# A change to a kernel

A Trainium2 kernel in raw Bass. Each change is traced through the code before it is run; then its result is given, and at the end why.

## The inputs

From the reference program:

~~~python
D_MODEL = 1024
BATCH = 1
SEQ = 256
DEPTH = 2
GRID_W = 64
CTX_LEN = 256
HEAD_DIM = 64
ROPE_THETA = 10000.0
Q_BLOCK = 128
MLA_HEADS = 8
MLA_Q_RANK = 256
MLA_KV_RANK = 128
MLA_NOPE = 64
MLA_ROPE = 32
MLA_V = 64
SWA_HEADS = 8
SWA_KV_HEADS = 2
SWA_GROUP = SWA_HEADS // SWA_KV_HEADS
WINDOW = 128
DIFF_HEADS = D_MODEL // (2 * HEAD_DIM)
D_FF = 2816
ALPHA = (2 * DEPTH) ** 0.25
BETA = (8 * DEPTH) ** -0.25
LN_EPS = 1e-5
RMS_EPS = 1e-6
NEG_INF = -1e30
N_EVEN = (DEPTH + 1) // 2
N_ODD = DEPTH // 2
EVEN_Q_SIZES = (MLA_Q_RANK, SWA_HEADS * HEAD_DIM)
EVEN_KV_SIZES = (MLA_KV_RANK, MLA_ROPE, SWA_KV_HEADS * HEAD_DIM, SWA_KV_HEADS * HEAD_DIM)
EVEN_Q_COLS = sum(EVEN_Q_SIZES)
EVEN_IN = EVEN_Q_COLS + sum(EVEN_KV_SIZES)
EVEN_OUT = MLA_HEADS * MLA_V + SWA_HEADS * HEAD_DIM
DIFF_QK_COLS = DIFF_HEADS * 2 * HEAD_DIM
ODD_IN = 3 * DIFF_QK_COLS
ODD_OUT = DIFF_HEADS * 2 * HEAD_DIM
DEPTH_2 = 1
D_MIX = 2 * D_MODEL
D_SSD = D_MIX // 2
D_SC = D_MIX - D_SSD
CHUNK = 128
def setup_inputs(seed=0):
    out = dict(first_inputs(seed))
    for name, value in second_inputs(seed + 1).items():
        if name != "x":
            out[name + "_2"] = value
    return out
def setup_inputs(seed=0):
    import zlib
    import numpy as np
    out = dict(_drawn_inputs(seed))
    spreads = {}
    factors = {'b_mod': 4.126,
     'ffn_conv_b': 6.977,
     'mla_q_norm': 8.0,
     'mla_w_qb': 3.184,
     'mla_kv_norm': 8.0,
     'swa_sink': 8.0,
     'diff_lam_q1': 3.116,
     'diff_lam_k2': 5.614,
     'diff_subln_g': 35.689,
     'sc_norm_2': 3.288,
     'norm_ffn_2': 2.896,
     'router_group_b_2': 33.216,
     'router_expert_b_2': 3.875,
     'norm_final_2': 22.785}
    for name, (base, spread) in spreads.items():
        noise = np.random.default_rng([zlib.crc32(name.encode()), seed]).standard_normal(out[name].shape)
        drawn = base * np.exp(spread * noise) if base else spread * noise
        out[name] = __import__('jax').numpy.asarray(drawn.astype(out[name].dtype))
    for name, factor in factors.items():
        out[name] = (out[name] * factor).astype(out[name].dtype)
    return out
~~~

## The kernel

This version passes the check below. Parts that the changes do not touch are left out, as marked.

~~~python
import math
from contextlib import ExitStack, nullcontext
import numpy as np
import concourse.bass as bass
from concourse import mybir
F32 = mybir.dt.float32
F32R = mybir.dt.float32r
ALU = mybir.AluOpType
ACT = mybir.ActivationFunctionType
AX = mybir.AxisListType
D = 1024
F = 2816
NF = F // 128
S = 256
NT = 272
# ... lines 16 to 24 left out
ARENA = 16800
# ... lines 26 to 29 left out
    at, n = {}, 0
# ... lines 31 to 39 left out
        at[name] = (n, cols)
# ... lines 41 to 43 left out
    at, n = {}, 0
# ... lines 45 to 50 left out
        at[name] = (n, cols)
        n += cols
    return at, n
def rope_table(dim):
    row = np.repeat(np.arange(S // 64), 64).astype(np.float32)
# ... lines 56 to 72 left out
    at, n = const_layout()
# ... lines 74 to 120 left out
    for half in range(2):
# ... lines 122 to 139 left out
    for half in range(2):
# ... lines 141 to 154 left out
        i, half = divmod(key[2], 2)
# ... lines 156 to 175 left out
        l, half, j = key[1:]
# ... lines 177 to 188 left out
        half, i = key[1:]
# ... lines 190 to 198 left out
    at, n = vec_layout()
# ... lines 200 to 236 left out
        self.engine, self.count = engine, {}
    def up(self, name, *key):
        signal = name.split(".")[0]
        assert self.home.setdefault(signal, self.engine) == self.engine, name
        n = self.count[signal] = self.count.get(signal, 0) + 1
        assert self.value.setdefault((name,) + key, n) == n, (name, key)
        return (self.final[signal] if self.final else None), 1
    def at(self, name, *key):
        if not self.final:
            return None, 1
        return self.final[name.split(".")[0]], self.value[(name,) + key]
class Banks:
    def __init__(self):
        self.of = {}
# ... lines 251 to 254 left out
        self.of[key] = self.order.pop(0)
        return self.of[key], self.freed.get(self.of[key])
    def give(self, bank, *mark):
        self.order.append(bank)
        self.freed[bank] = mark
# ... lines 260 to 267 left out
def build(nc, wts, xin, meta, vecs, conds, csts, out):
# ... lines 269 to 272 left out
    with ExitStack() as ctx:
        sb = lambda name, shape: ctx.enter_context(nc.sbuf_tensor(name, shape, F32))
        sem = lambda name: ctx.enter_context(nc.semaphore(name))
        ring = sb("ring", [128, SLOTS * SLOT])
        X = sb("X", [128, 8, 512])
# ... lines 278 to 291 left out
        small = sb("small", [128, 256])
        MT = sb("MT", [128, 128])
        cond = sb("cond", [128, 114])
        flag = ctx.enter_context(nc.sbuf_tensor("flag", [128, 1], mybir.dt.int32))
        ps = ctx.enter_context(nc.psum_tensor("ps", [128, 8, 512], F32))
# ... lines 297 to 299 left out
        VEC, CST, XIN, META, COND = (s_v, 16), (s_c, 16), (s_x, 16), (s_m, 16), (s_cd, 16)
        marks, banks, over_banks = Marks(), Banks(), Banks()
        up, at = marks.up, marks.at
        def V(name, i=0, n=1):
            return vec[:, vat[name][0] + i:vat[name][0] + i + n]
        def C(name, n=None):
            return cst[:, cat[name][0]:cat[name][0] + (n or cat[name][1])]
        def B(*key):
            return ps[:, banks.of[key], :]
        def bank(e, *key):
            b, freed = banks.take(*key)
            if freed:
                e.wait_ge(*at(*freed))
            return b
        ident = C("ident")
        EPS5, EPS6 = C("eps5"), C("eps6")
        top = [0]
        def area(*shape):
            n = int(np.prod(shape))
            a = arena[:, top[0]:top[0] + n]
            top[0] += n
            assert top[0] <= ARENA, top[0]
            if len(shape) == 1:
                return a
            if len(shape) == 2:
                return a.rearrange("p (a b) -> p a b", a=shape[0])
            return a.rearrange("p (a b c) -> p a b c", a=shape[0], b=shape[1])
# ... lines 327 to 414 left out
        def act_mod(e, l, c):
# ... lines 416 to 418 left out
            if half:
# ... lines 420 to 422 left out
                e.activation(mrow[:, :], B("mod", l, i)[0:4, :], ACT.Copy).then_inc(*up("mrow", l, i))
# ... lines 424 to 443 left out
        def dve_fold(e, tag, l, sc, sh, gname, bname, lg):
            e.wait_ge(*modulation(l, sc // 8))
            e.wait_ge(*modulation(l, sh // 8))
            for s in range(2):
                e.tensor_tensor(fold[:, s, :], V(f"{gname}{lg}", 0, 8), modv[l][:, sc:sc + 8, s], ALU.mult)
                e.tensor_tensor(fold[:, 4 + s, :], V(f"{bname}{lg}", 0, 8), modv[l][:, sc:sc + 8, s],
                                ALU.mult).then_inc(*up("fold.shift", tag, s))
                e.wait_ge(*at("fold.shift", tag, s))
                e.tensor_tensor(fold[:, 2 + s, :], fold[:, 4 + s, :], modv[l][:, sh:sh + 8, s], ALU.add)
            e.tensor_scalar(lnc[:, 0, :], V(f"{gname}{lg}", 0, 8), ALPHA, None, ALU.mult)
# ... lines 454 to 484 stand in the diff
            e.wait_ge(*at("fold", tag))
            for j in range(8):
                hb = N.HB[:, j % 3, :]
                e.wait_ge(*at("scaled", tag, j))
                if j >= 3:
                    e.wait_ge(*at("norm_low", tag, j - 3))
                for s, a, z in halves(n):
                    if not (s and j % 2):
                        t = e.activation(hb[:, a:z], N.T8[:, j, a:z], ACT.Identity, scale=fold[:, s, j:j + 1],
                                         bias=fold[:, 2 + s, j:j + 1])
                t.then_inc(*up("input", tag, j))
                if n == 512 and j % 2:
                    e.wait_ge(*at("scaled.ctx", tag, j))
                e.wait_ge(*at("input", tag, j))
                e.activation(H[0][:, j, :], hb, ACT.Copy).then_inc(*up("norm_high", tag, j))
# ... lines 500 to 517 stand in the diff
            if n == 512:
# ... lines 519 to 525 stand in the diff
                            e.wait_ge(*at("norm_low", tag, j - 3))
                        e.tensor_scalar(N.HB[:, j % 3, 256:512], N.T8[:, j, 256:512], fold[:, 1, j:j + 1],
                                        fold[:, 3, j:j + 1], ALU.mult, ALU.add).then_inc(*up("scaled.ctx", tag, j))
                if j:
                    i = j - 1
                    e.wait_ge(*at("norm_high", tag, i))
# ... lines 532 to 539 stand in the diff
                width = plan[c][1] // nk
                for m in range(mt_per):
                    j = i * mt_per + m
                    b = bank(e, "out", key, j)
                    for k in range(nk):
                        if j == 0:
                            e.wait_ge(*at(*arrive(k)))
                        t = mm3(e, ps[:, b, 0:n], w, slice(width * k + 128 * m, width * k + 128 * m + 128),
# ... lines 548 to 563 stand in the diff
            for i in range(8 // mt_per):
                c = index[key + (i,)]
                dve_low(e, c)
                for m in range(mt_per):
                    j = i * mt_per + m
                    e.wait_ge(*(at("used", c) if m == mt_per - 1 else at("tile", *key, j)))
                    if j == 0:
# ... lines 571 to 581 stand in the diff
        def ffn_parts(n):
            h2 = lambda a: PARTS[:, a * HALF * 512:a * HALF * 512 + HALF * n].rearrange("p (a b) -> p a b", a=HALF)
            return h2(0), h2(1)
        class Ffn:
            def __init__(self, l, n, arrive, tag):
                area(2 * HALF * 512)
                self.l, self.n, self.arrive, self.tag = l, n, arrive, tag
                self.T, self.SG = area(3, n), area(3, n)
        def pe_ffn(e, F_):
            l, n = F_.l, F_.n
# ... lines 592 to 610 left out
        def act_ffn(e, F_, put_off):
            l, n = F_.l, F_.n
            H2 = ffn_parts(n)
            for half in range(2):
                for i in range(HALF):
# ... lines 616 to 622 left out
                    e.activation(F_.T[:, z, :], B("gate", l, f)[:, 0:n], ACT.Identity, scale=V(f"cw{l}", 22 + f),
                                 bias=V(f"cb{l}", f)).then_inc(*up("middle", l, f))
# ... lines 625 to 627 left out
                    e.activation(F_.SG[:, z, :], F_.T[:, z, :], ACT.Silu).then_inc(*up("silu", l, f))
                    e.wait_ge(*at("gated", l, f))
                    if half and i == 0:
                        e.wait_ge(*at("used", index["down", l, 0, 7]))
                    e.activation(H2[0][:, i, :], F_.SG[:, z, :], ACT.Copy).then_inc(*up("part_high", l, f))
                    if put_off:
                        put_off.pop(0)()
                    if l == 0:
                        act_mod(e, 1, f)
# ... lines 637 to 643 stand in the diff
            nh = n // 256
            for half in range(2):
                for i in range(HALF):
                    f = HALF * half + i
# ... lines 648 to 650 left out
                    t3 = F_.T[:, z, :].rearrange("p (s t) -> p s t", s=nh)
                    dve_low(e, c)
                    e.wait_ge(*at("middle", l, f))
                    e.scalar_tensor_tensor(out=t3[:, :, 1:256], in0=g3[:, :, 0:255], scalar=V(f"cw{l}", f),
# ... lines 655 to 660 left out
                    e.tensor_tensor(F_.SG[:, z, :], F_.SG[:, z, :], B("up", l, f)[:, 0:n],
                                    ALU.mult).then_inc(*up("gated", l, f))
                    e.wait_ge(*at("part_high", l, f))
                    e.tensor_tensor(H2[1][:, i, :], F_.SG[:, z, :], H2[0][:, i, :].bitcast(F32),
                                    ALU.subtract).then_inc(*up("part_low", l, f))
# ... lines 666 to 683 left out
        def dve_rope(e, key, dst, rows, cos, sin, TMP):
# ... lines 685 to 695 left out
            e.tensor_tensor(dst[0:rows, 0:256], dst[0:rows, 0:256], tm, ALU.add).then_inc(*up("rope", *key))
# ... lines 697 to 701 left out
        QA, SQ, RS, HT = area(2, 512), area(2, 512), area(512), area(3, 512)
        top[0] = early
# ... lines 704 to 708 left out
        top[0] = 0
        N00 = Norm("n00", 512)
        top[0] = 0
        F0 = Ffn(0, 512, "n00", "n01")
        top[0] = ARENA - 16 * 512
        N01 = Norm("n01", 512)
        top[0] = 0
        Kd, Vd = area(8, 512), area(4, 1024)
        Qd = X[:, :, 256:512]
        TMPD = area(2, 512)
        PD, PAD, PTD = area(2, 2, 512), area(3, 2, 512), area(2, 4, 256)
        P3 = (PD[:, 0, :, :], PD[:, 1, :, :], TMPD)
        SQ1 = area(256)
        OD = parts(8, 256)
        lm, sg = small[:, 96:104], small[:, 104:105]
        top[0] = ARENA - 16 * 256
        N10 = Norm("n10", 256)
        XL = X[:, :, 0:256]
# ... lines 727 to 734 stand in the diff
                pe_mod(e, 0, c)
            pe_mod_end(e)
            c = index["abin", 0]
            w = weights(e, c)
# ... lines 739 to 778 left out
        def act_keep(e, dst, m, name, done, n=512):
            e.wait_ge(*done)
            e.activation(dst, B(*name)[0:m, 0:n], ACT.Copy).then_inc(*up(*name))
# ... lines 782 to 788 left out
        def act_rms(e, name, n, src):
            for m in range(n):
                e.wait_ge(*(at(name, m) if n > 1 else at(name)))
                e.activation(SQ[:, m, :], src(m), ACT.Square).then_inc(*up("squares", name, m))
            e.wait_ge(*at("sums", name))
            e.activation(RS[:, :], B("sums", name), ACT.Sqrt, bias=EPS6, scale=1.0).then_inc(*up("root", name))
            e.wait_ge(*at("unit", name, n - 1))
        def dve_rms(e, name, n, src, gname, dst):
            e.wait_ge(*at("root", name))
            e.reciprocal(RS[:, :], RS[:, :]).then_inc(*up("unit.inverse", name))
            e.wait_ge(*at("unit.inverse", name))
            for m in range(n):
                e.scalar_tensor_tensor(out=dst(m), in0=src(m), scalar=V(gname, m), in1=RS[:, :], op0=ALU.mult,
                                       op1=ALU.mult).then_inc(*up("unit", name, m))
# ... lines 803 to 1055 left out
        def act_scores(e, run, j, job):
# ... lines 1057 to 1061 left out
            for qt in range(2):
# ... lines 1063 to 1068 left out
                e.activation(PA3[z][qt][:, 0:nk], B("scores", run, j, qt)[:, 0:nk], ACT.Exp,
                             bias=nm[:, c0 + qt:c0 + qt + 1], scale=sc,
                             accum_out=sm[:, c0 + qt:c0 + qt + 1]).then_inc(*up("exp", run, j, qt))
            if kind == "swa":
                for qt in range(2):
                    e.activation(es[:, c0 + qt:c0 + qt + 1], V("sink", h), ACT.Exp, bias=nm[:, c0 + qt:c0 + qt + 1],
                                 scale=1.0).then_inc(*up("exp", run, j, 2 + qt))
# ... lines 1076 to 1112 left out
        def pe_values(e, run, j, job):
            kind, h, lat = job
            r, ot, first, second = job_of(job)
# ... lines 1116 to 1126 left out
        def act_values(e, run, j, job):
            r, ot, first, second = job_of(job)
# ... lines 1129 to 1133 left out
        def dve_values(e, run, j, job):
            r, ot, first, second = job_of(job)
# ... lines 1136 to 1257 left out
        def act_diff(e):
# ... lines 1259 to 1269 left out
            e.activation(SQ1[0:8, :], B("head_sums")[0:8, 0:256], ACT.Sqrt, bias=EPS6[0:8, :],
                         scale=1.0).then_inc(*up("root.head"))
# ... lines 1272 to 1294 left out
                e.scalar_tensor_tensor(out=Qd[:, h, :], in0=Qd[:, h, :], scalar=sg, in1=B("spread", h)[:, 0:256],
                                       op0=ALU.mult, op1=ALU.mult).then_inc(*up("od_unit", h))
# ... lines 1297 to 1315 left out
        def act_diff_scores(e, j):
            c0, z = 4 * (j % 3), j % 3
            e.wait_ge(*at("diff_max.shift", j))
            for qt in range(2):
                for a in range(2):
# ... lines 1321 to 1325 left out
                    e.activation(P3[z][:, qt, :] if a else PAD[:, z, qt, :], B("diff_scores", j, i), ACT.Exp,
                                 bias=nm[:, c0 + i:c0 + i + 1], scale=0.125,
                                 accum_out=sm[:, c0 + i:c0 + i + 1]).then_inc(*up("diff_exp", j, i))
        def dve_diff_scale(e, j):
# ... lines 1330 to 1332 left out
            e.reciprocal(rv[:, cols], sm[:, cols]).then_inc(*up("diff_weighed.share", j, 0))
# ... lines 1334 to 1365 left out
        def pe_head_sum(e, h):
            e.wait_ge(*at("diff_exp.square", h))
# ... lines 1368 to 1371 left out
        def act_diff_values(e, h):
# ... lines 1373 to 1375 left out
            e.activation(SQ1, Qd[:, h, :], ACT.Square).then_inc(*up("diff_exp.square", h))
        YP = parts(16, NT)
        top[0] = 0
        ZS, XC, YC, XD = area(8, NT), area(16, NT), area(8, NT), area(3, 1024)
        CBm, EE = area(4, 656), area(3, 656)
        dtr, dab, dtl, dtt, dA, aex = (area(48) for _ in range(6))
        bias6 = area(96)
# ... lines 1383 to 1385 left out
        SG2 = spare[:, 1360:1648].rearrange("p (a b) -> p a b", a=2)
        YS = XC[:, 8:16, :]
        sc_root = spare[:, 1648:1648 + NT]
        sd_root = ZS[:, 7, :]
# ... lines 1390 to 1408 stand in the diff
            for k in range(8):
                e.wait_ge(*at("normed", arrive, k))
                t = e.matmul(ps[0:n, b, 0:NT], V(w, n * k, n), UB8[arrive][:, k, :], start=k == 0, stop=k == 7)
            t.then_inc(*up("tokens", tag))
            banks.give(b, "token.row", tag)
            b = bank(e, "tokens.turned", tag)
            e.wait_ge(*at("token.row", tag))
            for c in range(3):
                o, m = TOFF[c], TLEN[c]
                t = e.transpose(ps[0:m, b, n * c:n * c + n], row[0:n, o:o + m], ident[0:n, 0:n])
            t.then_inc(*up("tokens.turned", tag))
            banks.give(b, "token.sum", tag)
        def dve_token_row(e, tag, n, row):
            e.wait_ge(*at("tokens", tag))
            e.wait_ge(*at("normed", "mix" if tag == "dt" else "ffn", 7))
            e.tensor_copy(row[0:n, :], B("tokens", tag)[0:n, 0:NT]).then_inc(*up("token.row", tag))
# ... lines 1425 to 1435 left out
        def pe_win(e):
            bank(e, "stat", "mix")
            for j in range(8):
                pe_stat(e, "mix", j, ZS)
            for i in range(12):
                c = index["win", i]
                weights(e, c)
                for m in range(2):
                    f = 2 * i + m
                    pe_win_tile(e, c, m, ("win", f))
                    banks.give(banks.of["win", f], *(("gate_z", f) if f < 8 else ("conv_x", f - 8, 2)))
                if i == 1:
                    pe_by_token(e, "dt", "wdt", 16, sc_root, "mix")
        def act_win(e):
# ... lines 1450 to 1456 stand in the diff
            for i in range(12):
                act_high(e, index["win", i])
                for f in (2 * i - 2, 2 * i - 1):
# ... lines 1460 to 1463 left out
        def act_win_tile(e, f):
            if f < 8:
                e.wait_ge(*win_done(f))
                e.activation(ZS[:, f, :], B("win", f)[:, 0:NT], ACT.Silu).then_inc(*up("gate_z", f))
# ... lines 1468 to 1473 left out
            e.activation(CV[:, z, :], B("win", f)[:, 0:NT], ACT.Identity, scale=V("scw", 48 + x),
                         bias=V("scb", x)).then_inc(*up("conv_tap", x))
            e.wait_ge(*at("conv_x", x, 2))
            e.activation(XC[:, x, :], CV[:, z, :], ACT.Silu).then_inc(*up("xc", x))
        def dve_win_tile(e, f):
# ... lines 1479 to 1483 left out
            for i, a in enumerate((2, 1, 0)):
                sft = 3 - a
                if i:
                    e.wait_ge(*at("conv_x", x, i - 1))
# ... lines 1488 to 1497 stand in the diff
                                ALU.subtract).then_inc(*up("u_low", j))
            for i in range(12):
                dve_low(e, index["win", i])
# ... lines 1501 to 1505 left out
        def act_time(e):
# ... lines 1507 to 1509 left out
            e.activation(dab, dab, ACT.Exp, scale=-1.0).then_inc(*up("time", 1))
            e.activation(aex[:, 0:16], V("alog", 0, 16), ACT.Exp)
            e.wait_ge(*at("time", 1))
            e.activation(dtl, dab, ACT.Ln, bias=1.0, scale=1.0).then_inc(*up("time", 2))
# ... lines 1514 to 1529 left out
        def act_sc_tile(e, f):
            x, part = divmod(f, 3)
            if part == 1:
# ... lines 1533 to 1535 left out
                e.activation(CG[:, x % 2, :], B("win", 24 + f)[:, 0:NT], ACT.Copy).then_inc(*up("sc_gate", x))
            elif part == 2:
                e.wait_ge(*at("sc_out", x, 4))
                e.activation(CG[:, x % 2, :], YC[:, x, :], ACT.Square).then_inc(*up("sc_square", x))
# ... lines 1540 to 1569 left out
        def act_sc_root(e, first, last):
# ... lines 1571 to 1573 left out
            e.activation(sc_root[0:16, :], B("sc_sum", first)[0:16, 0:NT], ACT.Sqrt, bias=EPS6[0:16, :],
                         scale=1.0).then_inc(*up("root.sc", first))
# ... lines 1576 to 1665 left out
        def act_head_decay(e, h):
# ... lines 1667 to 1674 left out
            e.activation(EE[:, z, 400:528], b[:, 144:272], ACT.Exp, bias=bc(5, 128),
                         scale=1.0).then_inc(*up("head_exp.far", h))
# ... lines 1677 to 1815 left out
        def act_last_tiles(e):
# ... lines 1817 to 1819 left out
            e.activation(sd_root[0:4, :], B("group_sums")[0:4, 0:NT], ACT.Sqrt, bias=EPS6[0:4, :],
                         scale=1.0).then_inc(*up("root.group"))
# ... lines 1822 to 1826 left out
        def pe_wout(e):
            bank(e, "stat", "ffn")
            for half in (1, 0):
                for i in range(4):
# ... lines 1831 to 1847 left out
                    if half:
                        b = bank(e, "spread.group", i)
                        e.wait_ge(*at("inverse.group"))
                        e.matmul(ps[:, b, 0:NT], ident[0:4, i:i + 1].to_broadcast([4, 128]), sd_root[0:4, :], start=True,
                                 stop=True).then_inc(*up("spread.group", i))
# ... lines 1853 to 1858 left out
        def act_wout(e):
            for half in (1, 0):
                for i in range(4):
                    act_high(e, index["wout", half, i])
                    if half:
                        if i == 0:
                            act_last_tiles(e)
                        for x in (2 * i, 2 * i + 1):
                            e.wait_ge(*at("ys_unit", x))
                            e.activation(YP[0][:, x, :], YS[:, x, :], ACT.Copy).then_inc(*up("ys_high", x))
                    else:
                        for j in (2 * i, 2 * i + 1):
                            e.wait_ge(*at("mixed", 0, j))
                            e.activation(ZS[:, j, :], R[:, j, :], ACT.Square).then_inc(*up("stat_square_act", "ffn", j))
        def dve_wout(e):
            for half in (1, 0):
                for i in range(4):
# ... lines 1876 to 1884 left out
                    if half:
                        e.wait_ge(*at("spread.group", i))
                        for x in (2 * i, 2 * i + 1):
# ... lines 1888 to 1891 left out
                            e.tensor_tensor(YP[1][:, x, :], YS[:, x, :], YP[0][:, x, :].bitcast(F32),
                                            ALU.subtract).then_inc(*up("ys_low", x))
        top[0] = 0
# ... lines 1895 to 1902 left out
        UM = area(8, NT)
        RSTD = area(NT)
        SGE = area(2, 512)
        CNT, CW = area(16), area(16)
        lg, comb, hot, pr = area(3, 20), area(3, 4, 4), area(3, 3, 4), area(3, 4, 4)
        sel, ew, col = area(3, 4), area(3, 4), area(8, 3)
        gm, m1, m2, ex, gs, w1, w2 = (col[:, i, :] for i in range(7))
        gh, h1, h2 = (hot[:, i, :, :] for i in range(3))
        UB8 = {"mix": UB, "ffn": UM}
        over_g = arena[:, 0:4 * NT].rearrange("p (a b) -> p a b", a=4)
        over_c = arena[:, 4 * NT:5 * NT]
        over_s = arena[:, 5 * NT:5 * NT + 12]
        top[0] = 0
# ... lines 1916 to 1921 stand in the diff
            e.tensor_tensor(h, src, over(m), ALU.is_equal).then_inc(*up("route", name, 1))
            e.wait_ge(*at("route", name, 1))
            e.tensor_tensor(h, h, C("rank").unsqueeze(1).to_broadcast([128, 3, 4]), ALU.mult).then_inc(*up("route", name, 2))
            e.wait_ge(*at("route", name, 2))
            e.tensor_reduce(col[:, 7, :], h, AX.X, ALU.max).then_inc(*up("route", name, 3))
# ... lines 1927 to 1929 left out
        def dve_route(e):
            e.memset(lg.rearrange("p a b -> p (a b)"), 0.0).then_inc(*up("route", "zero"))
            e.wait_ge(*at("route", "zero"))
            e.wait_ge(*at("tokens.turned", "ffn"))
            for c in range(3):
                n = TLEN[c]
                t = e.tensor_tensor(lg[0:n, c, :], B("tokens.turned", "ffn")[0:n, 20 * c:20 * c + 20], V("rb", 0, 20)[0:n, :], ALU.add)
            t.then_inc(*up("token.sum", "ffn"))
            e.wait_ge(*at("token.sum", "ffn"))
# ... lines 1939 to 1941 left out
            e.tensor_tensor(ew, gl, over(gm), ALU.subtract).then_inc(*up("route", "group_gap"))
# ... lines 1943 to 1946 left out
            e.tensor_reduce(sel, pr.rearrange("p c g e -> p c e g"), AX.X, ALU.add).then_inc(*up("route", "logits"))
# ... lines 1948 to 1952 left out
            e.tensor_tensor(ex, m2, m1, ALU.subtract).then_inc(*up("route", "gap"))
            e.wait_ge(*at("route_exp.group"))
            e.tensor_reduce(gs, ew, AX.X, ALU.add).then_inc(*up("route", "group_sum"))
# ... lines 1956 to 1959 left out
            e.reciprocal(w1, w1).then_inc(*up("route", "w1"))
# ... lines 1961 to 1964 left out
            e.tensor_tensor(h1, h1, over(w1), ALU.mult).then_inc(*up("route", "scaled"))
            e.wait_ge(*at("route", "scaled"))
# ... lines 1967 to 2077 left out
        def pe_expert_out(e, x):
            z, y = x % 2, x // 4
            bs = [banks.of["ey", y, n] if x % 4 else bank(e, "ey", y, n) for n in range(2)]
            for i in range(2):
# ... lines 2082 to 2085 left out
                for k in range(2 * i, 2 * i + 2):
                    hs = slice(128 * k, 128 * k + 128)
                    first, last = x % 4 == k == 0, x % 4 == k == 3
# ... lines 2089 to 2271 left out
        def dve_over(e):
# ... lines 2273 to 2284 left out
            for x in range(NE):
                e.wait_ge(*at("over_out.spread", x))
                e.tensor_copy(over_c, O("spread", x)[:, 0:NT]).then_inc(*up("over_added.cols", x))
# ... lines 2288 to 2295 left out
                for j in range(8):
                    e.wait_ge(*at("over_out", x, j))
                    e.tensor_tensor(R[:, j, :], R[:, j, :], O("ed", x, j)[:, 0:NT], ALU.add).then_inc(*up("over_added", x, j))
# ... lines 2299 to 2313 left out
        def tensor_program(e):
# ... lines 2315 to 2325 left out
            pe_norm(e, N11)
# ... lines 2327 to 2333 left out
            bank(e, "stat", "fin")
            for j in range(8):
                pe_stat(e, "fin", j, SQF)
        def scalar_program(e):
# ... lines 2338 to 2350 stand in the diff
            for j in range(8):
                e.wait_ge(*at("scaled", "n11", j))
                e.activation(R[:, j, 16:NT], N11.T8[:, j, :], ACT.Identity, bias=V("ln2b1", j),
                             scale=1.0).then_inc(*up("residual", "n11", j))
# ... lines 2355 to 2361 stand in the diff
                act_over(e)
# ... lines 2363 to 2369 stand in the diff
            dve_fold(e, "n00", 0, 32, 24, "ln1g", "ln1b", 0)
            dve_out(e, ("about",), 512, 2, 0, 16, "n00", ("residual", "x"))
            dve_norm(e, N00, X)
            dve_ffn(e, F0, "n00", ("n01", 1, 8, 0, "ln2g", "ln2b", 0))
            dve_norm(e, N01, X)
            dve_diff_inputs(e)
            dve_diff(e)
            dve_fold(e, "n10", 1, 32, 24, "ln1g", "ln1b", 1)
            dve_out(e, ("dout",), 256, 2, 1, 16, "n10", ("residual", "n01"))
            dve_norm(e, N10, XL)
            dve_ffn(e, F1, "n10")
            dve_norm(e, N11, XL, False)
# ... lines 2382 to 2393 stand in the diff
        def sync_program(e):
            for n, (key, c) in enumerate(plan):
                before = [m for m in range(n) if slot_of[m] == slot_of[n]]
                if before:
                    m = before[-1]
                    e.wait_ge(*(at(*whole_free[plan[m][0]]) if whole[m] else at("low", m)))
                elif slot_of[n] >= SLOTS:
# ... lines 2401 to 2403 left out
                if n == 7:
                    e.dma_start(X.rearrange("p a b -> p (a b)"), xin).then_inc(s_x, 16)
# ... lines 2406 to 2410 left out
            for h in range(2):
                e.wait_ge(*at("normed", "fin", 4 * h + 3))
                e.dma_start(out.rearrange("p (j t) -> p j t", j=8)[:, 4 * h:4 * h + 4, :],
                            OUT[:, 4 * h:4 * h + 4, 16:NT]).then_inc(s_out, 16)
# ... lines 2415 to 2420 stand in the diff
            turned_keys.clear()
            act_rows[0] = None
            banks.begin()
# ... lines 2424 to 2430 stand in the diff
        @block.sync
        def _(e):
# ... lines 2433 to 2439 stand in the diff
        @block.vector
        def _(e):
            run("DVE", vector_program, e)
# ... lines 2443 to 2469 left out
~~~

## The check

Each version is built for the chip and then run in the instruction-level simulator with its race detector on. The run must end, and the outputs must be finite and agree with the reference within bounds. A version can fail by a data race, a semaphore race, a deadlock, NaN or inf, wrong values, a read of memory that it has not written, or a refusal by the build. The simulator fills memory that was never written with NaN and refuses most reads of bytes that still belong to an earlier tile.

## Change 1, to the kernel above

~~~diff
--- before.py
+++ after.py
@@ -454,31 +454,69 @@
             e.tensor_scalar(lnc[:, 1, :], V(f"{bname}{lg}", 0, 8), ALPHA, None, ALU.mult).then_inc(*up("fold", tag))
         class Norm:
             def __init__(self, tag, n):
-                self.tag, self.n = tag, n
-                self.SQ, self.T8, self.HB = area(3, n), area(8, n), area(3, n)
-                self.RS, self.SD = area(n), area(n)
-        def pe_mean(e, tag, n, j):
-            e.wait_ge(*at("y", tag, j))
-            t = e.matmul(ps[:, banks.of["mean", tag], 0:n], C("o1024"), X[:, j, 0:n], start=j == 0, stop=j == 7)
+                self.tag, self.n, self.q = tag, n, n // 4
+                self.HB, self.T8, self.DB = area(3, n), area(8, n), area(n)
+                self.SQ = area(3, n)
+                rows = area(4, n // 4)
+                self.SH, self.MU, self.VR, self.RS = (rows[:, i, :] for i in range(4))
+        OWN = 3
+        def pe_sums(e, b, ones, x, q, start, stop):
+            for g in range(4):
+                t = e.matmul(ps[32 * g:32 * g + 32, b, 0:q], C(ones, 32), x[:, q * g:q * g + q], start=start, stop=stop)
+            return t
+        def pe_spread(e, b, x, q):
+            for g in range(4):
+                t = e.matmul(ps[:, b, q * g:q * g + q], ident[:, 32 * g:32 * g + 1].to_broadcast([128, 128]), x,
+                             start=True, stop=True)
+            return t
+        def pe_shift_sums(e, N):
+            b = bank(e, "shift_sums", N.tag)
+            e.wait_ge(*at("y", N.tag, 0))
+            pe_sums(e, b, "o128", X[:, 0, 0:N.n], N.q, True, True).then_inc(*up("moments.shift_sums", N.tag))
+            banks.give(b, "shift_row", N.tag)
+        def pe_shift(e, N):
+            b = bank(e, "shift", N.tag)
+            e.wait_ge(*at("shift_row", N.tag))
+            pe_spread(e, b, N.SH, N.q).then_inc(*up("moments.shift", N.tag))
+            banks.give(b, "center", N.tag, 7)
+            for i in range(2):
+                bank(e, "moment", N.tag, i)
+        def pe_moments(e, N, j):
+            tag, b = N.tag, [banks.of["moment", N.tag, i] for i in range(2)]
+            e.wait_ge(*(at("center", tag, j) if j < 3 else at("y", tag, j)))
+            pe_sums(e, b[0], "o1024", X[:, j, 0:N.n], N.q, j == 0, j == 7).then_inc(*up("moments.first", tag, j))
+            e.wait_ge(*at("square", tag, j))
+            pe_sums(e, b[1], "o1024", N.SQ[:, j % 3, :], N.q, j == 0, j == 7).then_inc(*up("moments", tag, j))
             if j == 7:
-                t.then_inc(*up("mean", tag))
-                banks.give(banks.of["mean", tag], "center", tag, 7)
+                banks.give(b[0], "variance.square", tag)
+                banks.give(b[1], "variance", tag)
         def pe_norm(e, N):
-            b = bank(e, "var", N.tag)
-            for j in range(8):
-                e.wait_ge(*at("square", N.tag, j))
-                e.matmul(ps[:, b, 0:N.n], C("o1024"), N.SQ[:, j % 3, :], start=j == 0,
-                         stop=j == 7).then_inc(*up("var", N.tag, j))
-            banks.give(b, "root.dev", N.tag)
+            b = bank(e, "mean", N.tag)
+            e.wait_ge(*at("variance.mean", N.tag))
+            pe_spread(e, b, N.MU, N.q).then_inc(*up("mean", N.tag))
+            banks.give(b, "scaled.centered", N.tag, OWN - 1)
+            b = bank(e, "mean_again", N.tag)
+            pe_spread(e, b, N.MU, N.q).then_inc(*up("mean.again", N.tag))
+            banks.give(b, "mean_copy", N.tag)
+            b = bank(e, "unit_dev", N.tag)
+            e.wait_ge(*at("variance.inverse", N.tag))
+            pe_spread(e, b, N.RS, N.q).then_inc(*up("mean.unit_dev", N.tag))
+            banks.give(b, "scaled", N.tag, 7)
+        def act_shift(e, N):
+            e.wait_ge(*at("moments.shift_sums", N.tag))
+            e.activation(N.SH, B("shift_sums", N.tag)[:, 0:N.q], ACT.Copy).then_inc(*up("shift_row", N.tag))
+        def act_squares(e, N, j):
+            tag = N.tag
+            e.wait_ge(*(at("center", tag, j) if j < 3 else at("y", tag, j)))
+            if j >= 3:
+                e.wait_ge(*at("moments", tag, j - 3))
+            e.activation(N.SQ[:, j % 3, :], X[:, j, 0:N.n], ACT.Square).then_inc(*up("square", tag, j))
         def act_norm(e, N, y, full=True):
             tag, n = N.tag, N.n
-            for j in range(8):
-                e.wait_ge(*at("center", tag, j))
-                if j >= 3:
-                    e.wait_ge(*at("var", tag, j - 3))
-                e.activation(N.SQ[:, j % 3, :], y[:, j, :], ACT.Square).then_inc(*up("square", tag, j))
-            e.wait_ge(*at("var", tag, 7))
-            e.activation(N.SD, B("var", tag)[:, 0:n], ACT.Sqrt, bias=EPS5, scale=1.0).then_inc(*up("root.dev", tag))
+            e.wait_ge(*at("variance", tag))
+            e.activation(N.VR, N.VR, ACT.Sqrt, bias=EPS5, scale=1.0).then_inc(*up("root.dev", tag))
+            e.wait_ge(*at("mean.again", tag))
+            e.activation(N.DB, B("mean_again", tag)[:, 0:n], ACT.Copy).then_inc(*up("mean_copy", tag))
             if not full:
                 return
             H = parts(8, n)
@@ -500,18 +538,40 @@
         def act_residual(e, N, y, j, nx):
             e.activation(y[:, j, 0:nx], N.T8[:, j, 0:nx], ACT.Identity, scale=lnc[:, 0, j:j + 1],
                          bias=lnc[:, 1, j:j + 1]).then_inc(*up("residual", N.tag, j))
+        def pool_norm(e, N, y):
+            e.wait_ge(*at("mean_copy", N.tag))
+            for j in range(OWN, 8):
+                e.tensor_tensor(y[:, j, :], y[:, j, :], N.DB, ALU.subtract).then_inc(*up("centered", N.tag, j))
+        def dve_shift(e, N, before):
+            e.wait_ge(*at("moments.shift", N.tag))
+            for j in range(8):
+                e.wait_ge(*(at(*before, j) if j > 2 else at("y", N.tag, j)))
+                e.tensor_tensor(X[:, j, 0:N.n], X[:, j, 0:N.n], B("shift", N.tag)[:, 0:N.n],
+                                ALU.subtract).then_inc(*up("center", N.tag, j))
         def dve_norm(e, N, y, full=True):
-            tag, n = N.tag, N.n
+            tag, n, q = N.tag, N.n, N.q
+            e.wait_ge(*at("moments.first", tag, 7))
+            e.tensor_copy(N.MU, B("moment", tag, 0)[:, 0:q]).then_inc(*up("variance.mean", tag))
+            e.wait_ge(*at("variance.mean", tag))
+            e.tensor_tensor(N.RS, N.MU, B("moment", tag, 0)[:, 0:q], ALU.mult).then_inc(*up("variance.square", tag))
+            e.wait_ge(*at("moments", tag, 7))
+            e.wait_ge(*at("variance.square", tag))
+            e.tensor_tensor(N.VR, B("moment", tag, 1)[:, 0:q], N.RS, ALU.subtract).then_inc(*up("variance", tag))
             e.wait_ge(*at("mean", tag))
-            for j in range(8):
+            def own(j):
                 e.tensor_tensor(y[:, j, :], y[:, j, :], B("mean", tag)[:, 0:n],
-                                ALU.subtract).then_inc(*up("center", tag, j))
+                                ALU.subtract).then_inc(*up("scaled.centered", tag, j))
+            own(0)
             e.wait_ge(*at("root.dev", tag))
-            e.reciprocal(N.RS, N.SD).then_inc(*up("scaled.inverse", tag))
-            e.wait_ge(*at("scaled.inverse", tag))
+            e.reciprocal(N.RS, N.VR).then_inc(*up("variance.inverse", tag))
+            for j in range(1, OWN):
+                own(j)
+            e.wait_ge(*at("mean.unit_dev", tag))
+            unit = B("unit_dev", tag)[:, 0:n]
             if not full:
                 for j in range(8):
-                    e.scalar_tensor_tensor(out=N.T8[:, j, :], in0=y[:, j, :], scalar=V("ln2g1", j), in1=N.RS, op0=ALU.mult,
+                    e.wait_ge(*(at("scaled.centered", tag, j) if j < OWN else at("centered", tag, j)))
+                    e.scalar_tensor_tensor(out=N.T8[:, j, :], in0=y[:, j, :], scalar=V("ln2g1", j), in1=unit, op0=ALU.mult,
                                            op1=ALU.mult).then_inc(*up("scaled", tag, j))
                 return
             H = parts(8, n)
@@ -519,7 +579,8 @@
                 e.wait_ge(*at("fold", tag))
             for j in range(9):
                 if j < 8:
-                    e.tensor_tensor(N.T8[:, j, :], y[:, j, :], N.RS, ALU.mult).then_inc(*up("scaled", tag, j))
+                    e.wait_ge(*(at("scaled.centered", tag, j) if j < OWN else at("centered", tag, j)))
+                    e.tensor_tensor(N.T8[:, j, :], y[:, j, :], unit, ALU.mult).then_inc(*up("scaled", tag, j))
                     if n == 512 and j % 2:
                         e.wait_ge(*at("scaled", tag, j))
                         if j >= 3:
@@ -532,8 +593,7 @@
                     e.tensor_tensor(H[1][:, i, :], N.HB[:, i % 3, :], H[0][:, i, :].bitcast(F32),
                                     ALU.subtract).then_inc(*up("norm_low", tag, i))
         def pe_out(e, key, nk, src, arrive, n, mt_per, l, tag, mean=True):
-            if mean:
-                bank(e, "mean", tag)
+            N = NORMS.get(tag) if mean else None
             for i in range(8 // mt_per):
                 c = index[key + (i,)]
                 w = weights(e, c)
@@ -548,16 +608,42 @@
                                 at_k(src, k, slice(0, n)), k, nk)
                     t.then_inc(*(up("used", c) if m == mt_per - 1 else up("tile", *key, j)))
                     banks.give(b, "y", key if not mean else tag, j)
-                    if mean and j:
-                        pe_mean(e, tag, n, j - 1)
+                    if N:
+                        pe_out_sums(e, N, j)
                 if key[0] == "about":
                     pe_mod(e, 0, 20 + i)
             pe_mod_end(e)
-            if mean:
-                pe_mean(e, tag, n, 7)
-        def act_out(e, key, mt_per):
+            if N:
+                pe_moments(e, N, 7)
+        def pe_out_sums(e, N, j):
+            if j == 1:
+                pe_shift_sums(e, N)
+            elif j == 2:
+                pe_shift(e, N)
+            elif j == 3:
+                pe_moments(e, N, 0)
+                pe_moments(e, N, 1)
+            elif j == 4:
+                pe_moments(e, N, 2)
+                pe_moments(e, N, 3)
+            elif j > 4:
+                pe_moments(e, N, j - 1)
+        def act_out_sums(e, N, j):
+            if j == 0:
+                act_shift(e, N)
+            elif j == 2:
+                for i in range(3):
+                    act_squares(e, N, i)
+            elif j > 2:
+                act_squares(e, N, j)
+        def act_out(e, key, mt_per, tag=None):
             for i in range(8 // mt_per):
                 act_high(e, index[key + (i,)])
+                if tag:
+                    for j in range(i * mt_per, i * mt_per + mt_per):
+                        act_out_sums(e, NORMS[tag], j)
+                    if i == 8 // mt_per - 2:
+                        e.activation(small[:, 127:128], EPS5, ACT.Sqrt)
                 if key[0] == "about":
                     act_mod(e, 0, 20 + i)
         def dve_out(e, key, n, mt_per, l, gt, tag, nxt):
@@ -571,11 +657,15 @@
                         e.wait_ge(*modulation(l, gt // 8))
                     if nxt:
                         e.wait_ge(*at(*nxt, j))
+                    if j > 2 and tag in NORMS:
+                        e.wait_ge(*at("center", tag, j))
                     for s, a, z in halves(n):
                         t = e.scalar_tensor_tensor(out=X[:, j, a:z], in0=B("out", key, j)[:, a:z],
                                                    scalar=modv[l][:, gt + j, s:s + 1], in1=X[:, j, a:z], op0=ALU.mult,
                                                    op1=ALU.add)
                     t.then_inc(*up("y", tag, j))
+                    if j == 2 and tag in NORMS:
+                        dve_shift(e, NORMS[tag], nxt)
                 if key[0] == "about":
                     dve_mod(e, 0, 20 + i)
             dve_mod_end(e)
@@ -637,7 +727,7 @@
                 if l == 0 and half:
                     act_mod(e, 1, 22)
                     act_mod(e, 1, 23)
-                act_out(e, ("down", l, half), 1)
+                act_out(e, ("down", l, half), 1, F_.tag if half else None)
         def dve_ffn(e, F_, gt_from, fold_next=None):
             l, n = F_.l, F_.n
             H2 = ffn_parts(n)
@@ -727,8 +817,9 @@
         R = XF[:, 0:8 * NT].rearrange("p (a b) -> p a b", a=8)
         top[0] = 0
         F1 = Ffn(1, 256, "n10", "n11")
-        top[0] = 0
+        top[0] = ARENA - 16 * 256
         N11 = Norm("n11", 256)
+        NORMS = {N.tag: N for N in (N00, N01, N10, N11)}
         def pe_inputs(e):
             e.wait_ge(*at("csr_low"))
             for c in range(8):
@@ -1390,19 +1481,30 @@
         UB = XD.rearrange("p a b -> p (a b)")[:, 0:8 * NT].rearrange("p (a b) -> p a b", a=8)
         def pe_stat(e, tag, j, sq):
             e.wait_ge(*at("stat_square" if tag == "mix" else "stat_square_act", tag, j))
-            t = e.matmul(ps[:, banks.of["stat", tag], 0:NT], C("o1024"), sq[:, j, :], start=j == 0, stop=j == 7)
+            t = pe_sums(e, banks.of["stat", tag], "o1024", sq[:, j, :], NT // 4, j == 0, j == 7)
             if j == 7:
                 t.then_inc(*up("stat", tag))
                 banks.give(banks.of["stat", tag], "root.stat", tag)
-        def act_stat_root(e, tag, rstd):
+                pe_stat_spread(e, tag)
+        def pe_stat_spread(e, tag):
+            b = bank(e, "stat_spread", tag)
+            e.wait_ge(*at("normed.inverse", tag))
+            pe_spread(e, b, STAT_ROWS[tag], NT // 4).then_inc(*up("stat.spread", tag))
+            banks.give(b, "normed", tag, 7)
+        def act_stat_root(e, tag):
             e.wait_ge(*at("stat", tag))
-            e.activation(rstd, B("stat", tag)[:, 0:NT], ACT.Sqrt, bias=EPS6, scale=1.0).then_inc(*up("root.stat", tag))
-        def dve_stat_norm(e, tag, rstd, gname, dst):
+            e.activation(STAT_ROWS[tag], B("stat", tag)[:, 0:NT // 4], ACT.Sqrt, bias=EPS6,
+                         scale=1.0).then_inc(*up("root.stat", tag))
+        def dve_stat_norm(e, tag, gname, dst):
+            row = STAT_ROWS[tag]
             e.wait_ge(*at("root.stat", tag))
-            e.reciprocal(rstd, rstd).then_inc(*up("normed.inverse", tag))
-            e.wait_ge(*at("normed.inverse", tag))
+            e.reciprocal(row, row).then_inc(*up("normed.inverse", tag))
+            if tag == "mix":
+                e.wait_ge(*at("joined"))
+            e.wait_ge(*at("stat.spread", tag))
             for j in range(8):
-                e.scalar_tensor_tensor(out=dst[:, j, :], in0=R[:, j, :], scalar=V(gname, j), in1=rstd, op0=ALU.mult,
+                e.scalar_tensor_tensor(out=dst[:, j, :], in0=R[:, j, :], scalar=V(gname, j),
+                                       in1=B("stat_spread", tag)[:, 0:NT], op0=ALU.mult,
                                        op1=ALU.mult).then_inc(*up("normed", tag, j))
         def pe_by_token(e, tag, w, n, row, arrive):
             b = bank(e, "tokens", tag)
@@ -1450,7 +1552,7 @@
             e.wait_ge(*META)
             e.wait_ge(*at("residual", "n11", 7))
             e.activation(R[:, :, 0:16], MT.rearrange("p (a b) -> p a b", a=8), ACT.Copy).then_inc(*up("joined"))
-            act_stat_root(e, "mix", sc_root)
+            act_stat_root(e, "mix")
             for j in range(8):
                 e.wait_ge(*at("normed", "mix", j))
                 e.activation(YP[0][:, j, :], UB[:, j, :], ACT.Copy).then_inc(*up("u_high", j))
@@ -1488,10 +1590,14 @@
                 e.scalar_tensor_tensor(out=CV[:, z, sft:NT], in0=B("win", f)[:, 0:NT - sft], scalar=V("scw", 16 * a + x),
                                        in1=CV[:, z, sft:NT], op0=ALU.mult, op1=ALU.add).then_inc(*up("conv_x", x, i))
         def dve_win(e):
-            e.wait_ge(*at("joined"))
+            e.wait_ge(*META)
+            meta_tile = MT.rearrange("p (a b) -> p a b", a=8)
+            e.tensor_tensor(ZS[:, :, 0:16], meta_tile, meta_tile, ALU.mult).then_inc(*up("stat_square.meta"))
             for j in range(8):
-                e.tensor_tensor(ZS[:, j, :], R[:, j, :], R[:, j, :], ALU.mult).then_inc(*up("stat_square", "mix", j))
-            dve_stat_norm(e, "mix", sc_root, "nmix", UB)
+                e.wait_ge(*at("residual", "n11", j))
+                e.tensor_tensor(ZS[:, j, 16:NT], R[:, j, 16:NT], R[:, j, 16:NT],
+                                ALU.mult).then_inc(*up("stat_square", "mix", j))
+            dve_stat_norm(e, "mix", "nmix", UB)
             for j in range(8):
                 e.wait_ge(*at("u_high", j))
                 e.tensor_tensor(YP[1][:, j, :], UB[:, j, :], YP[0][:, j, :].bitcast(F32),
@@ -1916,6 +2022,7 @@
         SQF, RSTF, OUT = area(8, NT), area(NT), area(8, NT)
         def over(a, n=4):
             return a.unsqueeze(2).to_broadcast([128, 3, n])
+        STAT_ROWS = {"mix": sc_root[:, 0:NT // 4], "ffn": RSTD[:, 0:NT // 4], "fin": RSTF[:, 0:NT // 4]}
         def dve_first_max(e, src, m, h, name):
             e.tensor_reduce(m, src, AX.X, ALU.max).then_inc(*up("route", name, 0))
             e.wait_ge(*at("route", name, 0))
@@ -2338,13 +2445,13 @@
             e.dma_start(cond[:, :], conds).then_inc(s_cd, 16)
             act_inputs(e)
             act_heads(e)
-            act_out(e, ("about",), 2)
+            act_out(e, ("about",), 2, "n00")
             act_norm(e, N00, X)
             act_ffn(e, F0, [lambda j=j: act_residual(e, N00, X, j, 512) for j in range(8)])
             act_norm(e, N01, X)
             act_diff_inputs(e)
             act_diff(e)
-            act_out(e, ("dout",), 2)
+            act_out(e, ("dout",), 2, "n10")
             act_norm(e, N10, XL)
             act_ffn(e, F1, [lambda j=j: act_residual(e, N10, XL, j, 256) for j in range(8)])
             act_norm(e, N11, XL, False)
@@ -2355,7 +2462,7 @@
             act_win(e)
             act_second_half(e)
             act_wout(e)
-            act_stat_root(e, "ffn", RSTD)
+            act_stat_root(e, "ffn")
             act_gather(e)
             act_experts(e)
             with over_capacity(e, "act"):
@@ -2363,7 +2470,7 @@
             for j in range(8):
                 e.wait_ge(*at("added", 3, j))
                 e.activation(SQF[:, j, :], R[:, j, :], ACT.Square).then_inc(*up("stat_square_act", "fin", j))
-            act_stat_root(e, "fin", RSTF)
+            act_stat_root(e, "fin")
         def vector_program(e):
             dve_inputs(e)
             dve_heads(e)
@@ -2382,12 +2489,12 @@
             dve_win(e)
             dve_second_half(e)
             dve_wout(e)
-            dve_stat_norm(e, "ffn", RSTD, "nffn", UM)
+            dve_stat_norm(e, "ffn", "nffn", UM)
             dve_gather(e)
             dve_experts(e)
             with over_capacity(e, "dve"):
                 dve_over(e)
-            dve_stat_norm(e, "fin", RSTF, "nfin", OUT)
+            dve_stat_norm(e, "fin", "nfin", OUT)
         offs = np.cumsum([0] + [128 * c for _, c in plan])
         whole_free = {("kvb", 0): ("key_tile", 3), ("qb", 0): ("query_tile", 3), ("qb", 1): ("query_tile", 7),
                       ("kvb", 1): ("key_tile", 7)}
@@ -2415,6 +2522,10 @@
             e.wait_ge(s_out, 32)
         def pool_program(e):
             e.dma_start(MT[:, :], meta).then_inc(s_m, 16)
+            pool_norm(e, N00, X)
+            pool_norm(e, N01, X)
+            pool_norm(e, N10, XL)
+            pool_norm(e, N11, XL)
         def run(engine, program, e):
             marks.begin(engine)
             high_at[0] = low_at[0] = 0
@@ -2424,7 +2535,7 @@
             over_banks.begin()
             program(e)
         for engine, program in (("PE", tensor_program), ("ACT", scalar_program), ("DVE", vector_program),
-                                ("SP", sync_program)):
+                                ("POOL", pool_program), ("SP", sync_program)):
             run(engine, program, Count())
         marks.final = {name: sem(name) for name in marks.home}
         block = ctx.enter_context(nc.Block())
@@ -2433,7 +2544,7 @@
             run("SP", sync_program, e)
         @block.gpsimd
         def _(e):
-            pool_program(e)
+            run("POOL", pool_program, e)
         @block.scalar
         def _(e):
             run("ACT", scalar_program, e)
~~~

### Trace

1. Hunks in order.
 - `Norm`: fields are now HB, T8, DB, SQ and four rows SH, MU, VR, RS of n/4. `pe_mean` is gone. New: `pe_sums`, `pe_spread`, shift and moment helpers, `act_shift`, `act_squares`.
 - `act_norm`: root taken on the rows, then DB copied from bank "mean_again".
 - `pool_norm`, `dve_shift`, `dve_norm`: tiles 0..2 centred on DVE, 3..7 on Pool.
 - `pe_out`, `act_out`, `dve_out`: sums interleaved with the projection. A dummy Sqrt goes to `small[:, 127:128]`.
 - `act_ffn` passes a tag; N11 moves to `ARENA - 16 * 256`; `NORMS` is added.
 - `pe_stat`, `act_stat_root`, `dve_stat_norm`: quarter rows, plus bank "stat_spread".
 - `dve_win`: meta square, and per-tile waits in place of "joined".
 - `STAT_ROWS`, call sites, and `pool_program` under `run("POOL", ...)`.

2. Norm size. New: 3n + 8n + n + 3n + n = 16n. Old: 3n + 8n + 3n + n + n = 16n. N01 still ends at 16800 and N10 likewise, so the assertion `top[0] <= ARENA` is unaffected. N11 covers 12704..16800.

3. Does early writing of SQ or SH hit live data? `Ffn` reserves 2·HALF·512, with HALF = 11 from NF = 22: 11264 columns, then T and SG. F0 ends at 14336. N01: HB 8608, T8 10144, DB 14240, SQ 14752, rows 16288. Only SQ and rows are written during the down projection, beyond 14336. DB and T8 come after "variance", hence after `moments` 7 and all projections. F1 ends at 11264 + 768 + 768 = 12800. N11.HB overlaps its last 96 columns but is never used, since `full=False` returns first. N11.SQ is 15776..16544, clear of F1, and of N10.T8 (13472..15520), which the residuals read.

4. N00 keeps T8 at 1536, where it stood before. If PARTS aliases the arena, H2[0][i] at 512i reaches T8[j] at i = j + 3, while `put_off.pop(0)()` has run residual j at i = j. HB, now at 0, is last read by "norm_low"; DVE issues that before "gated", for which ACT waits before writing part 0. In N10, SQ at 15776 overlaps PTD and SQ1 of the attention. The out matmuls come after their `arrive` waits, and `act_shift` comes after the second of them, so the attention's use is over. Where the "about" source sits is left out.

5. `pe_sums`: lhsT [128,32], moving [128,q], output partitions 32g..32g+32, with q = 128, 64 or 68. Each g has its own quadrant. The Trainium skill's PSUM page gives a start flag the zero region of one bank times the written quadrants, so four accumulations in one bank do not clear each other. `pe_spread`: column 32g of `ident` broadcast picks row 32g. All 128 rows of x were written, so no 0·NaN arises. Its four outputs are single start-and-stop groups at disjoint columns; clearing bits leaves data. 4·128 = 512 columns is one bank.

6. Deadlock at "about", mt_per 2. DVE gives y0; PE at j=1 issues `moments.shift_sums`; ACT's `act_shift` follows; PE at j=2 waits "shift_row" and spreads. DVE after y2 waits `moments.shift` and centres 0..7 under the residual "x" marks. ACT squares 0..2 after "center". PE at j=3 does moments 0 and 1, at j=4 moments 2 and 3. ACT's square 3 waits y3 and moments 0; square 7 waits moments 4, which PE does at j=5. Moments 7 comes after the loop. No cycle.

7. Same question for "down", mt_per 1. ACT at i=0 runs `act_high(c0)` and then blocks in `act_shift` until PE's j=1, which needs chunk 1 prepared. If `act_high` prepared only its own chunk, this would hang. The cursor `high_at[0] = low_at[0] = 0` shows state across calls, which suits preparing ahead; the body is left out, so no cycle is proven. This remains open.

8. `dve_shift(e, NORMS[tag], nxt)` unpacks `before`; for the second "down" half the argument lies in omitted lines. An in-place accumulation over DVE's own first-half result would carry such a mark. Nothing printed makes it None.

9. Banks. Two moment banks are held by name across the sums; the shift and output banks rotate with marks. "shift" is released at center 7, which DVE reaches without a later PE step. "mean" is freed by `scaled.centered` 2, "mean_again" by ACT's copy, "unit_dev" by "scaled" 7. DVE reads "mean" and ACT reads "mean_again", so the copies use different banks. DVE reading moment bank 0 while PE writes bank 1 is also apart.

10. Normalisation on DVE. RS is scratch for mean², read by "variance", and rewritten by the reciprocal after `root.dev`, which itself waited for "variance". MU·moment0 and moment1−RS have one PSUM input each; so do y·unit and the fused forms. Removing the shift before forming E[x²]−mean² keeps cancellation small, and layer normalisation ignores the shift. The output comes from T8, so X shifted in place is harmless. `e.wait_ge(*at("center", tag, j))` orders y3..y7 after centring.

11. Pool writes y3..7 after "mean_copy". That mark follows "variance", hence every moments read and every square. "scaled" waits "centered" for these tiles. Operands are SBUF only, as GpSimd requires. Residual n11 writes R[j] at 272j+16..272j+272: R[7] reaches 2176, inside X[4], whose read by "scaled" 4 is complete once "scaled" 7 is met; R[1] reaches X[1] after "scaled" 1. No lane is caught.

12. `dve_win`. The removed wait on "joined" covered META and residuals. Now `e.wait_ge(*META)` covers MT, and `at("residual", "n11", j)` covers R[j,16:]. ZS at 0..2176 no longer overlaps N11, which is what the move buys. Before the norm multiply over whole rows, `e.wait_ge(*at("joined"))` returns. `stat_square.meta` counts on the same DVE signal, ahead of the tiles PE waits for. PE waits `normed.inverse`, DVE waits `stat.spread`, and the chain from ACT's root is one-way. `sc_root` is reused as a token row only after "normed" 7, behind the spread's reading.

13. Each signal prefix stays on one engine: moments and mean on PE, variance, center and scaled on DVE, mean_copy, shift_row and square on ACT, centered on POOL. POOL is counted before finalisation. The constant "o128" and other uses of column 127 of `small` are left out; no conflict is printed.

14. Weighing: no fault follows from printed lines. The open risk is step 7, a hang if chunks are not prepared ahead. The riskiest new access is Pool's in-place centring of X, closed by the "centered" waits and `mean_copy`. The forecast is a pass.

Verdict before the run: it passes the check (chance of passing: 72 in 100).

### Result

The version passed the check. It also gave the right result on a Trainium2 chip.

## Why change 1 passed

A near version failed with a data race:

~~~text
PsumBankConflict: PSUM bank conflict (core 0): Activation READ(ps) and the earlier DVE READ(ps) both use PSUM bank 3, partitions 0-31, and nothing orders them: the earlier instruction is DVE instruction #437 and engine Activation is only synchronized with DVE instructions through #433.
Prior Instruction I-4482 : DVE TensorTensor out=[dt.float32@X_set+1024:[[4096, 128], [1, 512]]] in=[dt.float32@X_set+1024:[[4096, 128], [1, 512]], dt.float32@ps_set+1536:[[4096, 128], [1, 512]]] op=AluOpType.subtract  update:S[scaled]++1
[cut]
~~~

From that version to this one:

~~~diff
--- before.py
+++ after.py
@@ -456,8 +456,9 @@
             def __init__(self, tag, n):
                 self.tag, self.n, self.q = tag, n, n // 4
-                self.T8, self.HB, self.DB = area(8, n), area(3, n), area(n)
+                self.HB, self.T8, self.DB = area(3, n), area(8, n), area(n)
                 self.SQ = area(3, n)
                 rows = area(4, n // 4)
                 self.SH, self.MU, self.VR, self.RS = (rows[:, i, :] for i in range(4))
+        OWN = 3
         def pe_sums(e, b, ones, x, q, start, stop):
             for g in range(4):
@@ -494,4 +495,7 @@
             e.wait_ge(*at("variance.mean", N.tag))
             pe_spread(e, b, N.MU, N.q).then_inc(*up("mean", N.tag))
+            banks.give(b, "scaled.centered", N.tag, OWN - 1)
+            b = bank(e, "mean_again", N.tag)
+            pe_spread(e, b, N.MU, N.q).then_inc(*up("mean.again", N.tag))
             banks.give(b, "mean_copy", N.tag)
             b = bank(e, "unit_dev", N.tag)
@@ -512,6 +516,6 @@
             e.wait_ge(*at("variance", tag))
             e.activation(N.VR, N.VR, ACT.Sqrt, bias=EPS5, scale=1.0).then_inc(*up("root.dev", tag))
-            e.wait_ge(*at("mean", tag))
-            e.activation(N.DB, B("mean", tag)[:, 0:n], ACT.Copy).then_inc(*up("mean_copy", tag))
+            e.wait_ge(*at("mean.again", tag))
+            e.activation(N.DB, B("mean_again", tag)[:, 0:n], ACT.Copy).then_inc(*up("mean_copy", tag))
             if not full:
                 return
@@ -535,5 +539,4 @@
             e.activation(y[:, j, 0:nx], N.T8[:, j, 0:nx], ACT.Identity, scale=lnc[:, 0, j:j + 1],
                          bias=lnc[:, 1, j:j + 1]).then_inc(*up("residual", N.tag, j))
-        OWN = 3
         def pool_norm(e, N, y):
             e.wait_ge(*at("mean_copy", N.tag))
~~~

The easiest place to break was the mean's PSUM bank, because two engines need the spread mean at the same time: DVE subtracts it from tiles 0 to 2, and ACT copies it to `N.DB` for Pool, which the PSUM page says cannot read PSUM.

In the near version both read one bank. Before its copy ACT waited on DVE's "variance", which comes before the `own(j)` reads, and on `at("mean", tag)`, PE's mark, so nothing ordered its copy against those reads. The message shows this pair: an Activation READ and an earlier DVE `TensorTensor` subtract on bank 3, input `ps_set+1536`, output `X_set+1024`, which is tile 2 at 512 columns a tile. ACT was synchronised with DVE only through #433.

The deciding rule is on the PSUM page and in the message: two engines may not access one bank and quadrant together, reads against reads included.

Here `b = bank(e, "mean_again", N.tag)` gives a second copy. The mean's bank goes back only after `"scaled.centered", N.tag, OWN - 1`, and `bank` makes PE wait on that mark if it is handed the bank again. ACT waits on `mean.again` and reads only that copy, whose bank returns on "mean_copy".

The trace in hindsight. The forecast was right. Step 9 decided it: "DVE reads "mean" and ACT reads "mean_again", so the copies use different banks", with the release marks beside it.

Step 8 only left the argument of the second "down" half open, because its lines are left out. Step 11 says "R[7] reaches 2176, inside X[4]"; at 512 columns a tile X[4] spans 2048 to 2560, so that holds. Recounted: 16n per norm, F0 end 14336, N11 from 12704, q of 128, 64 and 68 all stand.

Step 7 rested on the unseen body of `act_high`, step 8 on omitted callers, step 4 partly on where PARTS lies. The pass settles the hang of step 7 and the argument of step 8 for the simulator; the chip run gave the right result too.

To carry over. When a change lets two engines read one PSUM result, check that they read different banks or that a wait orders the reads, and that each bank is released on the mark of its own last reader.
